# A change to a kernel

A Trainium2 kernel in raw Bass. Each change is traced through the code before it is run; then its result is given, and at the end why.

## The inputs

From the reference program:

~~~python
D_MODEL = 1024
BATCH = 1
SEQ = 256
DEPTH = 2
N_MIXERS = 2
N_MAMBA = (DEPTH + 1) // 2
N_MOBA = DEPTH // 2
SSM_EXPAND = 2
SSM_D_INNER = SSM_EXPAND * D_MODEL
SSM_HEAD_DIM = 64
SSM_HEADS = SSM_D_INNER // SSM_HEAD_DIM
SSM_GROUPS = 8
SSM_HEADS_PER_GROUP = SSM_HEADS // SSM_GROUPS
SSM_STATE = 128
SSM_CONV = 4
SSM_CHUNK = 256
SSM_CONV_DIM = SSM_D_INNER + 2 * SSM_GROUPS * SSM_STATE
SSM_IN_DIM = SSM_D_INNER + SSM_CONV_DIM + SSM_HEADS
ATTN_HEAD_DIM = 64
ATTN_HEADS = D_MODEL // ATTN_HEAD_DIM
MOBA_BLOCK = 256
MOBA_TOPK = 3
MOBA_Q_CHUNK = 16
ALIBI_MAX_BIAS = 8.0
D_FF = 2816
RMS_EPS = 1e-6
N_CONV_LAYERS = (DEPTH + N_MIXERS - 1) // N_MIXERS
N_NSA_LAYERS = DEPTH // N_MIXERS
CONV_WIDTH = 31
N_HEADS = 16
HEAD_DIM = 64
N_KV = 4
GROUP = N_HEADS // N_KV
ROT_DIM = HEAD_DIM // 4
ROPE_THETA = 500000.0
CMP_LEN = 32
CMP_STRIDE = 16
CMP_HIDDEN = 256
SEL_LEN = 64
SEL_TOPK = 16
WINDOW = 512
Q_BLOCK = 128
FFN_CONV_WIDTH = 3
EPS = 1e-6
PROJ_COLS = sum(PROJ_SIZES)
def setup_inputs(seed=0):
    out = dict(first_inputs(seed))
    for name, value in second_inputs(seed + 1).items():
        if name != "x":
            out[name + "_2"] = value
    return out
def setup_inputs(seed=0):
    import zlib
    import numpy as np
    out = dict(_drawn_inputs(seed))
    spreads = {}
    factors = {'ssm_conv_b': 6.036,
     'ssm_d': 4.882,
     'ssm_norm_w': 2.967,
     'conv_b_pw1_2': 3.838,
     'conv_ln_b_2': 4.021,
     'nsa_q_norm_2': 8.0,
     'nsa_kc_norm_2': 8.0,
     'nsa_ks_norm_2': 8.0,
     'nsa_kw_norm_2': 8.0,
     'nsa_pe_k_2': 8.0,
     'ffn_b_dw_2': 4.318}
    for name, (base, spread) in spreads.items():
        noise = np.random.default_rng([zlib.crc32(name.encode()), seed]).standard_normal(out[name].shape)
        drawn = base * np.exp(spread * noise) if base else spread * noise
        out[name] = __import__('jax').numpy.asarray(drawn.astype(out[name].dtype))
    for name, factor in factors.items():
        out[name] = (out[name] * factor).astype(out[name].dtype)
    return out
~~~

## The kernel

This version passes the check below. Parts that the changes do not touch are left out, as marked.

~~~python
from contextlib import ExitStack
import numpy as np
import concourse.bass as bass
from concourse import mybir
F32 = mybir.dt.float32
BF16 = mybir.dt.bfloat16
F32R = mybir.dt.float32r
ALU = mybir.AluOpType
ACT = mybir.ActivationFunctionType
AX_X = mybir.AxisListType.X
P = 128
L = 256
# ... lines 13 to 19 left out
SH = 32
# ... lines 21 to 25 left out
NCMP = 15
EPS = 1e-6
TRI = L + P
# ... lines 29 to 40 left out
LAYERS = [("ffn0", FSLOTS), ("ssm", 24 + 8), ("ffn1", FSLOTS), ("ffn2", FSLOTS), ("moba", 12 + 4),
          ("ffn3", FSLOTS), ("conf", 8 + 4), ("cffn0", FSLOTS), ("nsa", 10 + 4 + 4), ("cffn1", FSLOTS)]
# ... lines 43 to 61 left out
for _name, _n in [("ident", P), ("block", P), ("tri", TRI), ("mask_sq", TRI), ("mask_qk", TRI), ("dist", TRI),
# ... lines 63 to 65 left out
def constants():
# ... lines 67 to 78 left out
    put("mask_qk", np.where(ok, 0.0, -1e30))
# ... lines 80 to 98 left out
    def link(self, ins, behind=0):
# ... lines 100 to 102 left out
def build(nc, x_in, c_in, vec_in, small_in, con_in, mod_in, w_in, out):
    with ExitStack() as ctx:
# ... lines 105 to 152 left out
        w_hi = [rounded(f"w_hi{i}", a, SLOT) for i, a in enumerate(SPLIT_AT)]
        w_lo = [rounded(f"w_lo{i}", a + SLOT, SLOT) for i, a in enumerate(SPLIT_AT)]
# ... lines 155 to 160 left out
        cum_r = rounded("cum_r", at, TRI)
        sel_r = rounded("sel_r", at + TRI, SH)
        id_bf = nc.alloc_sbuf_tensor_at("id_bf", [P, P], BF16, offset=arena_at + 4 * (at + TRI + SH))
        mask_bf = nc.alloc_sbuf_tensor_at("mask_bf", [P, P], BF16, offset=arena_at + 4 * (at + TRI + 3 * SH))
        at += TRI + 5 * SH
# ... lines 166 to 178 left out
        Wd = part(at + 2 * INNER, WBUF, 2, TRI)
        assert at + 2 * INNER + WBUF * 2 * TRI <= SPLIT_AT[0]
# ... lines 181 to 192 left out
        PBUF = LAG + 1
        def pairs_of(at, n):
            return part(at, n, 2, TRI)
        PT = pairs_of(8192, 2)
        nmax = part(8192 + 4 * TRI, PBUF, 2, 2)
        psum_ = part(8192 + 4 * TRI + 4 * PBUF, PBUF, 2, 2)
        HR = nc.alloc_sbuf_tensor_at("HR", [P, KD * L + 2 * L], F32, offset=h_at)
        Pb_h = [HR[:, b * 2 * TRI:(b + 1) * 2 * TRI].rearrange("p (e t) -> p e t", e=2) for b in range(2)]
        Pb_moba = [pairs_of(9800, 2)[:, b] for b in range(2)] + Pb_h
        HEAD_START = 2
        WOVEN = ((0, 1), (2,), (3,), (4,))
        Pb_nsa = [pairs_of(0, 2)[:, b] for b in range(2)] + Pb_h
        O_hi = rounded("O_hi", 2048, KD, L)
        O_lo = rounded("O_lo", 6144, KD, L)
        H_hi_moba = rounded("H_hi_moba", 6144, KD, L)
        Hm_lo = rounded("Hm_lo", 3760, KD, LS)
        KC = part(8192, 2, L)
        VC = part(8704, 2, L)
        KC_swap, VC_swap = part(1024, 2, L), part(1536, 2, L)
        cos_g, sin_g = part(9216, L), part(9216 + L, L)
# ... lines 213 to 278 left out
        for n, (m, t0) in enumerate(CONV_POOL):
            PRODUCTS += [(n, m, tap, tap - t0) for tap in range(t0, 31)]
        used = []
        for n, (_, t0) in enumerate(CONV_POOL):
# ... lines 283 to 285 left out
        acc = ctx.enter_context(nc.psum_tensor("acc", [P, 4, 512], F32))
# ... lines 287 to 293 left out
        def cs(name, a, b):
            return con[:, CON[name] + a:CON[name] + b]
        ident = cs("ident", 0, P)
# ... lines 297 to 355 left out
        mask_done = sem("mask_done")
        max_ready = sem("max_ready")
# ... lines 358 to 373 left out
        head_used = sem("head_used")
# ... lines 375 to 426 left out
        BARE_NORMS = ("ssm", "moba", "nsa")
# ... lines 428 to 430 left out
        TURN = {"ffn0": 0, "ssm": 0, "ffn1": 2, "ffn2": 2, "moba": 2, "ffn3": 0, "conf": 0, "cffn0": 0, "nsa": 0, "cffn1": 2}
# ... lines 432 to 442 left out
        def buffer_of(n0, s):
            if n0 == AT_SLOT["ssm"] and s < 24:
                return s % 2
            if n0 == AT_SLOT["nsa"]:
# ... lines 447 to 453 left out
        def pairs_nsa():
            for j in range(KD):
                h = j // 4 * 8 + j % 4
                g = h // 4
                for b, (k, vc) in enumerate(((KS, 0), (KW, 256))):
                    yield dict(q=QR, k=k, v=V_nsa, kt=g // 2, tile=j, vcol=[vc + (g + e) * HD for e in (0, 1)], slope=None,
                               gate=h * NB + 1 + b, first=b == 0, last=b == 1, cmp=(h % 4, g))
# ... lines 461 to 519 left out
        def _(pool):
# ... lines 521 to 524 left out
            def attention(units, base, Pb, out=None):
                def low(j):
                    pool.wait_ge(ohi_ready, base["o"] + j + 1)
                    pool.tensor_tensor(O_lo[:, j, :], O[:, j, :], O_hi[:, j, :].bitcast(F32), ALU.subtract).then_inc(h_ready, 1)
                units = list(units)
                per = len(units) // KD
                for u in range(len(units) + 1):
                    if u < len(units):
                        b = u % PBUF
                        pool.wait_ge(norm_ready, base["u"] + u + 1)
                        for tt, (c0, c1) in enumerate(((0, P), (P, TRI))):
                            ins = pool.tensor_tensor(Pb[b][:, :, c0:c1], Pb[b][:, :, c0:c1],
                                                     psum_[:, b, tt, :].unsqueeze(2).to_broadcast([P, 2, c1 - c0]),
                                                     ALU.mult)
                        ins.then_inc(p_ready, 1)
                    t = u - LAG - 3
                    if t >= 0 and (t + 1) % per == 0:
                        low(t // per)
                for j in range((len(units) - LAG - 2) // per, KD):
                    low(j)
            def ssm(n0):
# ... lines 546 to 550 left out
                pool.tensor_copy(mask_bf[:, :], cs("mask_sq", 0, P)).then_inc(sel_ready, 1)
                load_mods(2 * MSLOTS + MRING, 2 * MSLOTS + 6 + MRING)
                for m in range(KI):
# ... lines 554 to 559 left out
                    if m:
# ... lines 561 to 563 left out
                        pool.tensor_tensor(sqz[:, 0, :], sqz[:, 0, :], square, ALU.add).then_inc(sqz_added, 1)
            def bare_add(sq0, square, done):
                for m in range(1, 1 + ADDED):
# ... lines 567 to 569 left out
                    pool.tensor_tensor(square(0), square(0), square(m), ALU.add).then_inc(bare_added, 1)
# ... lines 571 to 577 left out
            def ffn(name):
                i = FFNS.index(name)
                for m in range(1, 1 + FFN_ADDS):
# ... lines 581 to 583 left out
                    pool.tensor_tensor(sqr[:, 0, :], sqr[:, 0, :], sqr[:, square_at(m), :], ALU.add).then_inc(sq_added, 1)
# ... lines 585 to 594 left out
                for f in range(NF):
# ... lines 596 to 599 left out
                    pool.tensor_tensor(both, both, row.unsqueeze(1).to_broadcast([P, 2, L]), ALU.mult).then_inc(scaled_ready, 1)
# ... lines 601 to 605 left out
            def nsa(n0):
# ... lines 607 to 633 left out
                def turn(j):
# ... lines 635 to 647 left out
                    pool.tensor_tensor(to, moved, rot, ALU.add).then_inc(turned, 1)
# ... lines 649 to 701 left out
        def _(pe):
# ... lines 703 to 834 left out
            def ssm(n0):
# ... lines 836 to 878 left out
                c0 = 2 * SH
# ... lines 880 to 956 left out
            def score(a, u, base):
                both = ((0, slice(0, HD)), (1, slice(HD, P)))
                if u >= 1:
                    pe.wait_ge(mask_done, base["u"] + u)
# ... lines 961 to 967 left out
            def attention(units, base, Pb, started=0, weave=None):
                units = list(units)
                n = len(units)
                both = ((0, slice(0, HD)), (1, slice(HD, P)))
                for u in range(started, n + LAG + 1):
                    if u < n:
                        score(units[u], u, base)
                        if u < LAG:
                            for _ in range(4):
                                mm(acc[:, 3, :], zeros[:, 0:P], zeros[:, 0:1].to_broadcast([P, 512]), start=True,
                                   stop=True, skip_group_check=True)
                    if LAG <= u < n + LAG:
                        t = u - LAG
                        pe.wait_ge(p_ready, base["u"] + t + 1)
                        if t >= 1:
                            pe.wait_ge(pt_ready, base["u"] + t)
                        for e, _ in both:
                            pb = Pb[t % PBUF][:, e, :]
                            for c in range(0, TRI, P):
                                ins = pe.transpose(acc[:, 2 + e, c:c + P], pb[:, c:c + P], ident)
                        ins.then_inc(t_done, 1)
                    if u >= LAG + 1:
                        t = u - LAG - 1
                        a = units[t]
# ... lines 992 to 995 left out
                        pe.wait_ge(pt_ready, base["u"] + t + 1)
                        if a["first"] and a["tile"] >= 2:
                            pe.wait_ge(o_taken, base["o"] + a["tile"] - 1)
# ... lines 999 to 1009 left out
                        for e, _ in both:
                            v = a["vcol"][e]
                            ins = mm(dst[e][:, P:L], a["v"][:, 1, v:v + HD], PT[:, t % 2, e, L:TRI], start=False,
                                     stop=a["last"], skip_group_check=True)
                        ins.then_inc(o_done, 1)
                    if weave is not None and u >= n:
                        if u == n:
                            pe.wait_ge(mask_done, base["u"] + n)
# ... lines 1018 to 1042 left out
            def moba(n0):
                s0, f0 = state["split"], state["free"]
                units = list(pairs_moba())
                for s in range(12):
# ... lines 1047 to 1053 left out
                    for k in range(KD):
# ... lines 1055 to 1057 left out
                        for e in range(2):
                            for i, (w, x) in enumerate(((hi, H_hi_moba), (hi, H_lo), (lo, H_hi_moba))):
# ... lines 1060 to 1066 left out
                    if 12 - HEAD_START <= s + 1 < 12:
                        u = s + 1 - (12 - HEAD_START)
                        score(units[u], u, UNITS["moba"])
# ... lines 1070 to 1080 left out
                attention(units, UNITS["moba"], Pb_moba, HEAD_START, weave)
                project_parts(n0, 12, O_hi, O_lo, done=sum(len(w) for w in WOVEN), ahead=2)
            def conformer(n0):
# ... lines 1084 to 1093 left out
                def spread_both():
                    state["rcp"] += 1
                    pe.wait_ge(rcp_ready, state["rcp"])
                    for dst, r in ((stat[:, L:2 * L], rtok), (acc[:, 2, 0:L], rt1)):
                        for tt in range(2):
                            ins = mm(dst[:, tt * P:(tt + 1) * P], r[:, tt:tt + 1].to_broadcast([P, P]), ident,
# ... lines 1100 to 1133 left out
                def mean_of(m, first=False, last=False):
# ... lines 1135 to 1140 left out
                    ins = mm(gu[:, 0, 0:L], per_d[:, 0:1].to_broadcast([P, P]), CV[:, m, :], start=first, stop=last,
# ... lines 1142 to 1190 left out
            def nsa(n0):
                qk = [(0, Q), (2, Q), (4, Q), (6, Q), (0, KS), (0, KW)]
                f0, s0 = state["free"], state["split"] + 1
                units = list(pairs_nsa())
                def project(s, values=False, within={}):
                    pe.wait_ge(split_ready, s0 + SPLIT_NSA.index(s) + 1)
                    if SPLIT_NSA.index(s) >= 2:
                        pe.wait_ge(pair_free, state["free"] - 1)
                    b = buffer_of(n0, s)
                    bank, hi, lo = up[:, state["free"] % 2, :], w_hi[b], w_lo[b]
                    for k in range(KD):
                        if s == 0:
                            state["h"] += 1
                            pe.wait_ge(h_ready, state["h"])
                        if s == 1 and k == 3:
                            spread_root()
                        if k in within:
                            within[k]()
                        for e in range(2):
                            for i, (w, x) in enumerate(((hi, H_hi_nsa), (hi, H_lo), (lo, H_hi_nsa))):
                                if values:
                                    a, b = x[:, k, e * P:(e + 1) * P], w[:, k * L:(k + 1) * L]
                                else:
                                    a, b = w[:, k * L + e * P:k * L + (e + 1) * P], x[:, k, :]
                                ins = mm(bank[:, e * L:(e + 1) * L], a, b, start=(k == 0 and e == 0 and i == 0),
                                         stop=(k == KD - 1 and i == 2), skip_group_check=True)
                    ins.then_inc(slot_done, 1)
                    state["free"] += 1
                def sums():
                    state["sq"] += KD
                    for m in (0, *range(1 + ADDED, KD)):
                        if m == 0:
                            pe.wait_ge(bare_added, ADDED * (BARE_NORMS.index("nsa") + 1))
# ... lines 1224 to 1229 left out
                def head_sums(j):
                    state["sq"] += 1
                    pe.wait_ge(sq_ready, state["sq"])
                    if j == 5:
                        pe.wait_ge(head_inv, 2)
                    for i in (2 * j, 2 * j + 1):
                        for tt in range(2):
                            c = 4 * i + 2 * tt
                            ins = mm(stat[:, c:c + 2], sq12[:, i, tt * P:(tt + 1) * P], cs("block", 0, P)[:, 0:P:HD],
                                     start=(c == 0), stop=True, skip_group_check=True)
                    if j in (3, 4, 5):
                        ins.then_inc(stat_ready, 1)
                def first_scores(u):
                    pe.wait_ge(head_used, 5 + u)
                    score(units[u], u, UNITS["nsa"])
                def spread(n):
                    j = HEAD_ORDER[n]
                    pe.wait_ge(head_wide, n + 1)
                    if j == 1:
                        pe.wait_ge(hidv_ready, 1)
                    if j == 4:
                        pe.wait_ge(head_used, 4)
                    for e in range(2):
                        for tt in range(2):
                            c = 8 * j + 4 * e + 2 * tt
                            ins = pe.transpose(acc[:, j if j < 4 else j - 2, e * L + tt * P:e * L + (tt + 1) * P],
                                               inv_rep[:, c * HD:(c + 2) * HD], ident)
                    ins.then_inc(head_spread, 1)
# ... lines 1258 to 1268 left out
                def turn_compressed(s, c):
                    pe.wait_ge(hidrow_ready, c + 1)
                    bank = (acc[:, 3, :], acc[:, 1, :])[c]
                    for m in range(2):
                        at = m if (n0 + s) % RING < (n0 + s + 1) % RING else 1 - m
                        ins = mm(bank[:, L + 60 * m:L + 60 * m + 60], hid_rows[:, at * P:(at + 1) * P],
                                 cs("stack", 0, 60), start=(m == 0), stop=True, skip_group_check=True)
# ... lines 1276 to 1278 left out
                project(0)
                sums()
                project(1)
                pe.wait_ge(split_ready, s0)
                misc_wait()
                for k in range(KD):
                    for i, (x, w) in enumerate(((H_hi_nsa, wgl_hi), (H_lo, wgl_hi), (H_hi_nsa, wgl_lo))):
# ... lines 1286 to 1288 left out
                project(2)
# ... lines 1290 to 1294 left out
                project(3)
                head_sums(0)
                compress(4, 0)
                head_sums(1)
                project(6)
                turn_compressed(4, 0)
                project(7)
# ... lines 1302 to 1308 left out
                head_sums(2)
                compress(8, 1)
                pe.wait_ge(kcsq_ready, 1)
                mm(acc[:, 2, 0:30], cs("block", 0, P), sqb[:, 0:30], start=True, stop=True,
                   skip_group_check=True).then_inc(kcsum_ready, 1)
                head_sums(3)
                project(10)
                turn_compressed(8, 1)
                for n in range(4):
                    spread(n)
                project(11)
                head_sums(4)
# ... lines 1321 to 1325 left out
                                 start=(g == 0 and m == 0), stop=(m == 1), skip_group_check=True)
                ins.then_inc(vcmp_done, 1)
                pe.wait_ge(head_used, 4)
                pe.wait_ge(kdiag_ready, 1)
                for tt in range(2):
                    for j in range(KD):
                        ins = mm(acc[:, tt, j * HD:(j + 1) * HD], Q[:, j, tt * P:(tt + 1) * P],
                                 kdiag[:, (j // 4) * HD:(j // 4 + 1) * HD], start=(j == 0), stop=True,
                                 skip_group_check=True)
                ins.then_inc(cmp_scored, 1)
                project(12, values=True, within={2: lambda: spread(4), 4: lambda: head_sums(5)})
                project(13, values=True, within={1: lambda: spread(5), 3: lambda: first_scores(0),
                                                 6: lambda: first_scores(1)})
                pe.wait_ge(vcmp_ready, 1)
                pe.wait_ge(pair_free, state["free"])
                pe.wait_ge(cmp_shared, 1)
                for g in range(4):
                    for tt in range(2):
                        ins = pe.transpose(up[:, g // 2, ((g % 2) * 2 + tt) * P:((g % 2) * 2 + tt + 1) * P],
                                           pc[:, tt, g * P:(g + 1) * P], ident)
                ins.then_inc(cmp_turned, 1)
                attention(units, UNITS["nsa"], Pb_nsa, HEAD_START)
                state["split"] = s0 + SPLIT_NSA.index(14)
                project_parts(n0, 14, O_hi, O_lo)
            pe.wait_ge(setup_done, 4)
            ffn("ffn0")
            ssm(AT_SLOT["ssm"])
            ffn("ffn1")
            ffn("ffn2")
            moba(AT_SLOT["moba"])
            ffn("ffn3")
            conformer(AT_SLOT["conf"])
            ffn("cffn0")
            nsa(AT_SLOT["nsa"])
            ffn("cffn1")
        @block.scalar
        def _(act):
            state = dict(x=0, h=0, xn=0, stat=0, free=0, hid=0, silu=0, dwc=0, misc=0, aux_v=0, mod=0, spread=0)
# ... lines 1364 to 1368 left out
            def root(width, bank=stat, step=1):
                state["stat"] += 1
                state["spread"] += 1
# ... lines 1372 to 1460 left out
            def ssm(n0):
# ... lines 1462 to 1504 left out
                for s in range(BARE, 24):
# ... lines 1506 to 1524 left out
                    if c == RING + 2:
                        act.wait_ge(misc_ready, 3)
                        act.activation(cum_r[:, :], misc[:, 2 * SH:2 * SH + TRI], ACT.Copy).then_inc(aux_s, 1)
# ... lines 1528 to 1538 left out
                for j in range(KI):
                    if j >= WBUF:
                        act.wait_ge(y_done, j - WBUF + 1)
                    for e in range(2):
# ... lines 1543 to 1545 left out
                        act.activation(Wd[:, j % WBUF, e, L:TRI], acc[:, h % 2, L:TRI], ACT.Exp,
# ... lines 1547 to 1557 left out
            def raise_scores(u, base, Pb):
                act.wait_ge(max_ready, base["u"] + u + 1)
                b = u % PBUF
                for e in range(2):
                    for tt, (c0, c1) in enumerate(((0, P), (P, TRI))):
                        ins = act.activation(Pb[b][:, e, c0:c1], Pb[b][:, e, c0:c1], ACT.Exp,
                                             bias=nmax[:, b, tt, e:e + 1], accum_out=psum_[:, b, tt, e:e + 1])
                ins.then_inc(pexp_ready, 1)
            def attention(units, base, Pb, out=None, started=0):
                n = len(list(units))
                per = n // KD
                def high_out(j):
                    act.wait_ge(o_taken, base["o"] + j + 1)
                    act.activation(O_hi[:, j, :], O[:, j, :], ACT.Copy).then_inc(ohi_ready, 1)
                for u in range(started, n + LAG):
                    if u >= LAG:
                        t = u - LAG
                        act.wait_ge(t_done, base["u"] + t + 1)
                        if t >= 2:
                            act.wait_ge(o_done, base["u"] + t - 1)
                        act.activation(PT[:, t % 2, :, :], acc[:, 2:4, 0:TRI], ACT.Copy).then_inc(pt_ready, 1)
                    if u < n:
                        raise_scores(u, base, Pb)
                    if u >= n and out is not None:
                        high(out, 14 + u - n, done=out + 12 + u - n)
                    t = u - LAG - 3
                    if t >= 0 and (t + 1) % per == 0:
                        high_out(t // per)
                for j in range((n - 3) // per, KD):
                    high_out(j)
# ... lines 1588 to 1602 left out
            def bare_row(n0):
# ... lines 1604 to 1606 left out
                act.wait_ge(spread_ready, state["spread"])
# ... lines 1608 to 1620 left out
            def moba(n0):
# ... lines 1622 to 1637 left out
                for j in range(BARE, 12):
# ... lines 1639 to 1643 left out
                    if 12 - HEAD_START <= j + 1 < 12:
                        raise_scores(j + 1 - (12 - HEAD_START), UNITS["moba"], Pb_moba)
                attention(pairs_moba(), UNITS["moba"], Pb_moba, started=HEAD_START)
# ... lines 1647 to 1666 left out
            def conformer(n0):
# ... lines 1668 to 1673 left out
                for m in range(KD):
                    if m == 4:
                        state["spread"] += 1
                        act.wait_ge(spread_ready, state["spread"])
# ... lines 1678 to 1685 left out
                for i, (n, m, tap, nth) in enumerate(PRODUCTS):
# ... lines 1687 to 1724 left out
            def nsa(n0):
                base = UNITS["misc_at_nsa"]
# ... lines 1727 to 1733 left out
                def values(n, c):
# ... lines 1735 to 1740 left out
                def head_root(c0, c1):
                    state["stat"] += 1
                    act.wait_ge(stat_ready, state["stat"])
                    act.activation(inv12[:, c0:c1], stat[:, c0:c1], ACT.Sqrt, scale=1.0 / HD,
                                   bias=eps[:, 0:1]).then_inc(root_ready, 1)
                def widen(group, n0, n1):
                    act.wait_ge(head_inv, group)
                    for j in HEAD_ORDER[n0:n1]:
                        act.activation(inv_rep[:, 8 * j * HD:8 * (j + 1) * HD].rearrange("p (c d) -> p c d", c=8),
                                       inv12[:, 8 * j:8 * j + 8].unsqueeze(2).to_broadcast([P, 8, HD]), ACT.Copy,
# ... lines 1751 to 1753 left out
                act.wait_ge(spread_ready, state["spread"])
# ... lines 1755 to 1758 left out
                act.wait_ge(misc_ready, base + 1)
                act.activation(gate_rows[0:48, :], misc[0:48, 0:L], ACT.Copy).then_inc(misc_used, 1)
                act.wait_ge(misc_ready, base + 2)
# ... lines 1762 to 1789 left out
                square(4)
                split(13)
                head_root(32, 40)
                widen(2, 4, 5)
                square(5)
                head_root(40, 48)
                widen(3, 5, 6)
                act.wait_ge(cmp_shifted, 1)
                act.activation(pc, pc, ACT.Exp).then_inc(cmp_raised, 1)
                values(n0 + 12, 0)
                raise_scores(0, UNITS["nsa"], Pb_nsa)
                values(n0 + 13, L)
                raise_scores(1, UNITS["nsa"], Pb_nsa)
                act.wait_ge(cmp_turned, 1)
                act.activation(PC.rearrange("p g t -> p (g t)"), up[:, :, :].rearrange("p a t -> p (a t)"),
                               ACT.Copy).then_inc(cmp_ready, 1)
                attention(pairs_nsa(), UNITS["nsa"], Pb_nsa, out=n0, started=HEAD_START)
                split(17)
                state["h"] += KD
            act.wait_ge(c_landed, 16)
            act.activation(cact[:, :], cact[:, :], ACT.Silu).then_inc(cact_ready, 1)
            act.wait_ge(setup_done, 4)
            def gated_ffn(name):
                high(AT_SLOT[name], 0)
                high(AT_SLOT[name], 1)
                enter_ffn(name, lambda m: modsc[:, m:m + 1], mod=True)
                ffn(AT_SLOT[name])
            def plain_ffn(name, i):
# ... lines 1818 to 1845 left out
            high(AT_SLOT["nsa"], 0)
            high(AT_SLOT["nsa"], 1)
            enter_nsa()
            nsa(AT_SLOT["nsa"])
            plain_ffn("cffn1", 1)
        @block.vector
        def _(dve):
# ... lines 1853 to 1882 left out
            def mod_vectors(mod, half, shifted=False, parts=(Hs_hi, Hs_lo)):
                state["mod"] += 1
                dve.wait_ge(mod_used, MSLOTS * (mod + 1))
                dve.tensor_tensor(modv[:, :], modraw[:, mod % 2, :], v1("mod_b", mod * 24, 24),
                                  ALU.add).then_inc(mod_reduced, 1)
                dve.wait_ge(mod_reduced, mod + 1)
                link(dve.tensor_scalar(gate[:, mod % 2, :], modv[:, 16:24], half, None, ALU.mult))
                dve.scalar_tensor_tensor(out=modsc[:, :], in0=modv[:, 8:16], scalar=1.0,
                                         in1=v1("norm_g", mod * KD, KD), op0=ALU.add,
                                         op1=ALU.mult).then_inc(modvec_ready, 1)
                if shifted:
                    shift = modv[:, 0:KD].unsqueeze(2).to_broadcast([P, KD, LS - L])
# ... lines 1895 to 1897 left out
            def first_vectors(ks):
# ... lines 1899 to 1903 left out
                link(dve.tensor_tensor(*pairs, ALU.add))
                link(dve.tensor_copy(Xp[:, a:b, L:LS], modv[:, a:b].unsqueeze(2).to_broadcast([P, b - a, LS - L])))
                dve.scalar_tensor_tensor(out=modsc[:, a:b], in0=modv[:, KD + a:KD + b], scalar=1.0,
                                         in1=v1("norm_g", a, b - a), op0=ALU.add, op1=ALU.mult).then_inc(modvec_ready, 1)
# ... lines 1908 to 1922 left out
            def update(m, how):
                if isinstance(how, int):
                    ins = dve.scalar_tensor_tensor(out=X[:, m, :], in0=acc_t(m), scalar=gate[:, how, m:m + 1],
                                                   in1=X[:, m, :], op0=ALU.mult, op1=ALU.add)
                elif how == "bias":
                    dve.wait_ge(xf_ready, m + 1)
                    ins = dve.scalar_tensor_tensor(out=X[:, m, :], in0=acc_t(m), scalar=v1("b_pw2", m),
                                                   in1=X[:, m, :], op0=ALU.add, op1=ALU.add)
                else:
                    ins = dve.tensor_tensor(X[:, m, :], acc_t(m), X[:, m, :], ALU.add)
                ins.then_inc(x_ready, 1)
            def update_ffn(n0, how, then=None, enter=None, scale=None, parts=(Hs_hi, Hs_lo)):
                if n0 == 0:
                    dve.wait_ge(mod_used, 2 * MSLOTS)
                    dve.tensor_tensor(modv[:, 16:24], modraw[:, 0, 16:24], v1("mod_b", 16, 8), ALU.add).then_inc(mod_reduced, 1)
# ... lines 1938 to 1944 left out
                if then == AT_SLOT["nsa"]:
# ... lines 1946 to 1979 left out
            def ffn(n0, i=None, then=None, mod=None, how=None, enter=None, scale=None, parts=(Hs_hi, Hs_lo)):
# ... lines 1981 to 1983 left out
                def after(s, it):
# ... lines 1985 to 1987 left out
                    if f is not None:
                        o, a, b = act_buf[:, f % 2, :], cp[:, f % 2, 0, 0:L], cp[:, f % 2, 1, 0:L]
                        if i is not None:
# ... lines 1991 to 1998 left out
                            link(dve.tensor_scalar(o, a, w[2], col("ffn_db", i * NF), ALU.mult, ALU.add))
                            link(dve.scalar_tensor_tensor(out=o[:, 1:L], in0=a[:, 0:L - 1], scalar=w[1],
                                                          in1=o[:, 1:L], op0=ALU.mult, op1=ALU.add))
                            dve.scalar_tensor_tensor(out=o[:, 2:L], in0=a[:, 0:L - 2], scalar=w[0], in1=o[:, 2:L],
                                                     op0=ALU.mult, op1=ALU.add).then_inc(dwc_ready, 1)
                    if s + 3 + 6 * (it if isinstance(it, int) else 0) < FSLOTS:
                        low(n0, s + 3, it)
                    if f is not None:
# ... lines 2007 to 2009 left out
                        else:
                            ins = dve.scalar_tensor_tensor(out=o, in0=b, scalar=cp[:, f % 2, 1, L:L + 1], in1=o,
                                                           op0=ALU.add, op1=ALU.mult)
# ... lines 2013 to 2043 left out
            def ssm(n0):
                v, e, lnu, u = (soft[:, i] for i in range(4))
                dt = dtT[:, :, :]
                def heads(a):
                    return a.unsqueeze(1).to_broadcast([P, 2, SH])
                def step_front():
                    misc_wait()
                    link(dve.tensor_tensor(v, misc[:, L:L + 2 * SH].rearrange("p (a h) -> p a h", a=2),
                                           heads(v1("dt_bias", 0, SH)), ALU.add))
# ... lines 2053 to 2062 left out
                def step_middle():
                    dve.wait_ge(aux_s, 3)
                    link(dve.tensor_scalar(u, e, 1.0, -1.0, ALU.add, ALU.add))
# ... lines 2066 to 2069 left out
                def step_back():
                    link(dve.tensor_tensor(lnu, lnu, u, ALU.mult))
                    link(dve.tensor_tensor(lnu, lnu, e, ALU.add))
                    dt4 = dt.unsqueeze(2).to_broadcast([P, 2, 4, SH])
                    negA4 = negA.unsqueeze(1).unsqueeze(1).to_broadcast([P, 2, 4, SH])
                    link(dve.scalar_tensor_tensor(out=dt, in0=v, scalar=0.0, in1=lnu, op0=ALU.max, op1=ALU.add))
# ... lines 2076 to 2085 left out
                for s in range(BARE, 24):
# ... lines 2087 to 2094 left out
                    if c < 16:
                        dve.wait_ge(lead_ready, c + 1)
                        for tap in range(1, 4):
                            for t in range(2):
                                o = XBC[:, 2 * c + t, tap:L]
                                ins = dve.scalar_tensor_tensor(out=o, in0=up[:, s % 2, t * L:(t + 1) * L - tap],
                                                               scalar=v1("conv_w", (3 - tap) * 32 + 2 * c + t), in1=o,
                                                               op0=ALU.mult, op1=ALU.add)
# ... lines 2103 to 2117 left out
                    if c == RING + 2:
# ... lines 2119 to 2121 left out
                        dve.tensor_tensor(cum_r[SH:2 * SH, :], misc[SH:2 * SH, 2 * SH:2 * SH + TRI],
# ... lines 2123 to 2126 left out
                def weights(j):
# ... lines 2128 to 2130 left out
                    cb = acc[:, 2 + (j // 2) % 2, 0:TRI].unsqueeze(1).to_broadcast([P, 2, TRI])
                    dve.tensor_tensor(Wd[:, j % WBUF, :, :], Wd[:, j % WBUF, :, :], cb, ALU.mult).then_inc(w_ready, 1)
                def scale_x(n):
                    dve.wait_ge(xt_ready, n + 1)
                    dve.tensor_tensor(
                        XT[:, :, n * L:(n + 1) * L].rearrange("p a (h c) -> p a h c", c=HD),
                        misc[:, :].rearrange("p (a h c) -> p a h c", a=2, c=HD),
                        dtT[:, 0:2, 4 * n:4 * n + 4].unsqueeze(3).to_broadcast([P, 2, 4, HD]),
                        ALU.mult).then_inc(xt_used, 1)
                def skip(m):
# ... lines 2141 to 2143 left out
                    dve.scalar_tensor_tensor(out=Yt[:, m % YBUF, :], in0=XBC[:, m, :], scalar=v1("ssm_d", m),
                                             in1=up[:, m % 2, 0:L], op0=ALU.mult, op1=ALU.add).then_inc(y_free, 1)
# ... lines 2146 to 2198 left out
            def normalise(a, t, base):
                b = t % PBUF
                dve.wait_ge(pexp_ready, base["u"] + t + 1)
                ins = dve.reciprocal(psum_[:, b], psum_[:, b])
                if a["gate"] is not None:
                    link(ins)
                    c = a["gate"]
                    ins = dve.tensor_tensor(psum_[:, b], psum_[:, b], gates[:, :, c:c + 4 * NB + 1:4 * NB], ALU.mult)
                ins.then_inc(norm_ready, 1)
            def mask(a, u, base, Pb):
                b = u % PBUF
                dve.wait_ge(score_ready, base["u"] + u + 1)
                if u >= PBUF:
                    dve.wait_ge(t_done, base["u"] + u - PBUF + 1)
                if a["slope"] is not None:
                    for e in range(2):
                        ins = dve.scalar_tensor_tensor(out=Pb[b][:, e, :], in0=cs("dist", 0, TRI),
                                                       scalar=a["slope"][e], in1=acc[:, e, 0:TRI], op0=ALU.mult,
                                                       op1=ALU.add)
                else:
                    ins = dve.tensor_tensor(Pb[b], acc[:, 0:2, 0:TRI],
                                            cs("mask_qk", 0, TRI).unsqueeze(1).to_broadcast([P, 2, TRI]), ALU.add)
                ins.then_inc(mask_done, 1)
                dve.wait_ge(mask_done, base["u"] + u + 1)
                dve.tensor_reduce(nmax[:, b, 0, :], Pb[b][:, :, 0:P], AX_X, ALU.max, negate=True)
                dve.tensor_reduce(nmax[:, b, 1, :], Pb[b][:, :, P:TRI], AX_X, ALU.max,
                                  negate=True).then_inc(max_ready, 1)
            def attention(units, base, Pb, out=None, started=0):
                units = list(units)
                n = len(units)
                def take(t):
                    a = units[t]
                    if a["last"]:
                        dve.wait_ge(o_done, base["u"] + t + 1)
                        dve.tensor_copy(O[:, a["tile"], :], up[:, a["tile"] % 2, 0:L]).then_inc(o_taken, 1)
                for u in range(started, n + LAG + 2):
                    if u < n:
                        a = units[u]
                        mask(a, u, base, Pb)
                    if 1 <= u <= n:
                        normalise(units[u - 1], u - 1, base)
                    if u >= LAG + 2:
                        take(u - LAG - 2)
                    if n <= u < n + 3 and out is not None:
                        low(out, 14 + u - n, nth=SPLIT_NSA.index(14 + u - n))
# ... lines 2244 to 2248 left out
            def bare_take(s, dst, scale):
                state["shift"] += 1
                dve.wait_ge(shiftc_ready, state["shift"])
                dve.scalar_tensor_tensor(out=dst, in0=bare_at[s][:, :, 0:L], scalar=scale,
                                         in1=row.unsqueeze(1).to_broadcast([P, 2, L]), op0=ALU.mult,
                                         op1=ALU.mult).then_inc(pair_free, 1)
            def bare_norm(hi, behind=None):
# ... lines 2256 to 2260 left out
                for m in range(KD):
                    state["raw"] += 1
                    dve.wait_ge(raw_ready, state["raw"])
                    dve.scalar_tensor_tensor(out=H_lo[:, m, :], in0=H[:, m, :], scalar=modv[:, m:m + 1],
                                             in1=hi[:, m, :].bitcast(F32), op0=ALU.add, op1=ALU.subtract).then_inc(h_ready, 1)
# ... lines 2266 to 2269 left out
            def moba(n0):
# ... lines 2271 to 2279 left out
                units = list(pairs_moba())
                for s in range(5, 14):
                    u = s - (14 - HEAD_START)
                    if u >= 0:
                        mask(units[u], u, UNITS["moba"], Pb_moba)
                    if u >= 1:
                        normalise(units[u - 1], u - 1, UNITS["moba"])
# ... lines 2287 to 2290 left out
                attention(units, UNITS["moba"], Pb_moba, started=HEAD_START)
# ... lines 2292 to 2296 left out
            def conformer(n0):
# ... lines 2298 to 2310 left out
                def scale_glu(m):
# ... lines 2312 to 2316 left out
                    dve.tensor_tensor(glu_in[:, :, :], banks[m % 4].rearrange("p (a t) -> p a t", a=2),
                                      row.unsqueeze(1).to_broadcast([P, 2, L]), ALU.mult).then_inc(glu_scaled, 1)
                def glu(m):
                    state["silu"] += 1
                    dve.wait_ge(silu_ready, state["silu"])
                    dve.scalar_tensor_tensor(out=UP[:, m, 30:30 + L], in0=glu_in[:, 0, :], scalar=v1("b_pw1", m),
                                             in1=glu_in[:, 1, :], op0=ALU.add, op1=ALU.mult).then_inc(glu_ready, 1)
                ready = [(at, scale_glu, m) for m, at in enumerate(SCALE_AT)]
                ready += [(at + 3 if m else 0, glu, m) for m, at in enumerate(SCALE_AT)]
                ready.sort(key=lambda r: (r[0], r[2]))
                done = 0
                for m in CONV_DVE:
                    own = DVE_TAPS[m]
                    for tap in range(own):
# ... lines 2331 to 2335 left out
                        if tap == 0:
# ... lines 2337 to 2339 left out
                            ins = dve.tensor_scalar(part_sum, UP[:, m, 0:L], v1("w_dw", m), v1("b_dw", m), ALU.mult,
                                                    ALU.add)
# ... lines 2342 to 2346 left out
                        else:
                            ins = dve.scalar_tensor_tensor(out=CV[:, m, :] if tap == own - 1 else part_sum,
                                                           in0=UP[:, m, tap:tap + L],
                                                           scalar=v1("w_dw", tap * KD + m), in1=part_sum,
                                                           op0=ALU.mult, op1=ALU.add)
# ... lines 2352 to 2355 left out
                    ins = dve.tensor_tensor(CV[:, m, :], CV[:, m, :], acc[:, 2, L:2 * L], ALU.add)
                    if m == 6:
                        link(ins)
                        dve.wait_ge(diag_done, 1)
                        ins = dve.tensor_tensor(CV[:, m, :], CV[:, m, :], acc[:, 1, 0:L], ALU.add)
                    if m == 5:
                        link(ins)
                        dve.wait_ge(pool_added, pool_adds(3))
                        ins = dve.tensor_tensor(CV[:, m, :], CV[:, m, :], pool_five, ALU.add)
# ... lines 2365 to 2368 left out
                for m in (4, 6):
                    dve.wait_ge(sq_ready, SQ_AT["cffn0"] - KD + m + 2)
                    dve.tensor_tensor(H[:, m, :], H[:, m, :], H[:, m + 1, :], ALU.add).then_inc(pair_added, 1)
# ... lines 2372 to 2383 left out
            def nsa(n0):
                def split(s):
                    low(n0, s, nth=SPLIT_NSA.index(s))
                state["misc"] = UNITS["misc_at_nsa"] + 2
# ... lines 2388 to 2395 left out
                def head_norm_pair(n):
                    j = HEAD_ORDER[n]
                    dve.wait_ge(head_spread, n + 1)
                    dve.wait_ge(turned, max(4, j + 1))
                    inv = acc[:, j if j < 4 else j - 2, :].rearrange("p (a t) -> p a t", a=2)
                    v = QR[:, 2 * j:2 * j + 2, :] if j < 4 else (KS, KW)[j - 4]
                    ins = dve.tensor_tensor(v, v, inv, ALU.mult)
                    if j < 4:
                        v = Q[:, 2 * j:2 * j + 2, :]
                        ins = dve.scalar_tensor_tensor(out=v, in0=v, scalar=v1(gains[j]), in1=inv, op0=ALU.mult,
                                                       op1=ALU.mult)
                    ins.then_inc(head_used, 1)
                def take(i, s, dst):
# ... lines 2409 to 2411 left out
                    dve.tensor_tensor(dst, up[:, i % 2, :].rearrange("p (a t) -> p a t", a=2),
                                      row2.unsqueeze(1).to_broadcast([P, 2, L]), ALU.mult).then_inc(pair_free, 1)
# ... lines 2414 to 2451 left out
                for m in range(2):
                    for g in range(4):
                        ins = dve.tensor_copy(hr[:, m, g, :, 0:NCMP],
                                              hc[:, m, g, :].unsqueeze(1).to_broadcast([P, 4, NCMP]))
                ins.then_inc(hidr_ready, 1)
                for n in range(4):
                    head_norm_pair(n)
# ... lines 2459 to 2466 left out
                for tt in range(2):
                    add = cs("cmp_add", tt * 32, tt * 32 + NCMP).unsqueeze(1).unsqueeze(1).to_broadcast([P, 2, 4, NCMP])
                    for half in range(2):
                        link(dve.tensor_tensor(
                            p3[:, tt].rearrange("p (a b r) n -> p a b r n", a=2, b=2)[:, :, half, :, 0:NCMP],
                            acc[:, tt, :].rearrange("p (a r b n) -> p a r b n", a=2, r=4, b=2)[:, :, :, half, 0:NCMP],
                            add, ALU.add))
                link(dve.tensor_reduce(s3, p3[:, :, :, 0:NCMP], AX_X, ALU.max))
                link(dve.tensor_scalar(s3, s3, -1e29, None, ALU.max))
                dve.tensor_tensor(p3[:, :, :, 0:NCMP], p3[:, :, :, 0:NCMP], s3.unsqueeze(3).to_broadcast([P, 2, AH, NCMP]),
                                  ALU.subtract).then_inc(cmp_shifted, 1)
                head_norm_pair(4)
                inverses(5, 6)
                head_norm_pair(5)
                units = list(pairs_nsa())
                mask(units[0], 0, UNITS["nsa"], Pb_nsa)
                dve.wait_ge(cmp_raised, 1)
                link(dve.tensor_reduce(s3, p3[:, :, :, 0:NCMP], AX_X, ALU.add))
                link(dve.tensor_scalar(st32[:, 0, :], st32[:, 0, :], 1e-30, None, ALU.max))
                link(dve.reciprocal(st32[:, 0, :], st32[:, 0, :]))
                g3 = gates.rearrange("p a (h b) -> p a h b", b=NB)[:, :, :, 0]
                dve.tensor_tensor(s3, s3, g3, ALU.mult).then_inc(cmp_weighed, 1)
                mask(units[1], 1, UNITS["nsa"], Pb_nsa)
                normalise(units[0], 0, UNITS["nsa"])
                state["free"] += 10
                attention(units, UNITS["nsa"], Pb_nsa, out=n0, started=HEAD_START)
                split(17)
                state["split"] += len(SPLIT_NSA)
                update_slots(n0 + 14, 2, "plain", AT_SLOT["cffn1"], ffn_gain(1))
            dve.memset(ones[:, :], 1.0).then_inc(setup_done, 1)
            dve.memset(eps[:, :], EPS).then_inc(setup_done, 1)
            dve.memset(per_d[:, :], 1.0 / D).then_inc(setup_done, 1)
            dve.memset(zeros[:, :], 0.0).then_inc(setup_done, 1)
            dve.wait_ge(cact_ready, 1)
            for i in range(GATE_SLOT):
                fold(0, i)
                if i == 1:
# ... lines 2504 to 2512 left out
            shift = modv[:, 0:KD].unsqueeze(2).to_broadcast([P, KD, LS - L])
# ... lines 2514 to 2531 left out
            ffn(AT_SLOT["cffn0"], i=0, then=AT_SLOT["nsa"], how="plain", scale=lambda m: v1("mix_g", KD + m),
                parts=(H_hi_nsa, H_lo))
            nsa(AT_SLOT["nsa"])
            ffn(AT_SLOT["cffn1"], i=1, how="plain")
XR = {"end": 10 * KD}
UNITS = {
    "moba": dict(u=0, o=0),
    "nsa": dict(u=KD, o=KD),
    "misc_at_nsa": 3,
}
def kernel(x, c, norm_g, mod_w, mod_b, ffn_w_gate, ffn_w_up, ffn_w_down, ssm_w_in, ssm_conv_w, ssm_conv_b,
# ... lines 2543 to 2606 left out
    stream = {
# ... lines 2608 to 2615 left out
        "nsa": nsa_slots(1, 2) + nsa_q[0:2] + wide(ktiles(nsa_ck_w1_2[0]), P) + nsa_q[2:4] + wide(ktiles(nsa_cv_w1_2[0]), P)
# ... lines 2617 to 2634 left out
~~~

## The check

Each version is built for the chip and then run in the instruction-level simulator with its race detector on. The run must end, and the outputs must be finite and agree with the reference within bounds. A version can fail by a data race, a semaphore race, a deadlock, NaN or inf, wrong values, a read of memory that it has not written, or a refusal by the build. The simulator fills memory that was never written with NaN and refuses most reads of bytes that still belong to an earlier tile.

## Change 1, to the kernel above

~~~diff
--- before.py
+++ after.py
@@ -2216,8 +2216,14 @@
                                                        scalar=a["slope"][e], in1=acc[:, e, 0:TRI], op0=ALU.mult,
                                                        op1=ALU.add)
                 else:
-                    ins = dve.tensor_tensor(Pb[b], acc[:, 0:2, 0:TRI],
-                                            cs("mask_qk", 0, TRI).unsqueeze(1).to_broadcast([P, 2, TRI]), ALU.add)
+                    for e in range(2):
+                        for tt, (c0, c1) in enumerate(((0, P), (P, TRI))):
+                            ins = dve.tensor_tensor_reduce(Pb[b][:, e, c0:c1], acc[:, e, c0:c1], cs("mask_qk", c0, c1), -1.0,
+                                                           3e38, ALU.add, ALU.min, nmax[:, b, tt, e:e + 1])
+                    ins.then_inc(mask_done, 1)
+                    dve.wait_ge(mask_done, base["u"] + u + 1)
+                    dve.tensor_copy(psum_[:, b, 0, 0:1], nmax[:, b, 0, 0:1]).then_inc(max_ready, 1)
+                    return
                 ins.then_inc(mask_done, 1)
                 dve.wait_ge(mask_done, base["u"] + u + 1)
                 dve.tensor_reduce(nmax[:, b, 0, :], Pb[b][:, :, 0:P], AX_X, ALU.max, negate=True)
~~~

### Trace

1. The diff has one hunk, in the DVE `mask` helper, in the `else` arm taken when `a["slope"] is None`.
   - Removed on that path: one `tensor_tensor` over both heads, and the two `tensor_reduce(..., ALU.max, negate=True)`, now skipped by `return`.
   - Added: four `tensor_tensor_reduce` per unit. They read `acc[:, e, c0:c1]` (PSUM banks 0 and 1) and `mask_qk`, and write `Pb[b]` and `nmax[:, b, tt, e:e+1]`.
   - Moved: `mask_done` is incremented by the last of the four, and `max_ready` by a new `tensor_copy` into `psum_[:, b, 0, 0:1]`.

2. Which units use it? `pairs_nsa` yields `slope=None`, with KD = 8 tiles times 2, so 16 units, and `base["u"]` = 8. `mask` tests for a slope, but the body of `pairs_moba` is left out. NSA alone is enough to exercise the new arm.

3. Semaphore counts. At u=0 the last reduce takes `mask_done` to 9, and the wait is `base["u"] + u + 1` = 9. At u=8 both are 17; at u=15 both are 24. `max_ready` rises once per unit through the copy, and ACT waits `base["u"] + u + 1`. The PE waits `mask_done` before the next score, so `acc[:, 0:2]` is not overwritten before the four reads. Counts close.

4. Do the reduces write `nmax` before ACT reads it? The four outputs are (tt=0,e=0), (1,0), (0,1), (1,1), which fill all of `nmax[:, b]`. The DVE queue is FIFO, and the increment sits on the last reduce; the DVE then waits for it before the copy releases `max_ready`. The accumulator read belongs to the instruction as the Trainium skill page "VectorE: DVE Perf Modes" describes it. Closed.

5. Does the copy into `psum_` collide? ACT overwrites `psum_[:, b, tt, e]` through `accum_out` only after `max_ready`, so the copied value is discarded. Old readers of slot b are `normalise` and the pool multiply for unit u − PBUF. `t_done` for that unit follows `p_ready`, which follows the multiply, and `if u >= PBUF: dve.wait_ge(t_done, ...)` covers it. For the first units, `psum_` starts at 8192+1536+4·PBUF, past `sin_g`, which ends at 9728. Earlier users of that region are in part left out. No fault is shown here.

6. Operand legality. Each reduce has one PSUM tensor and one SBUF tensor, within the limit of one PSUM input. The output is fp32 SBUF and 3e38 is within fp32 range. The builder's signature for `tensor_tensor_reduce` is not printed; the positional order reads as scale −1.0, seed 3e38, `op0` add, `op1` min, accumulator output.

7. What value lands in `Pb`? The old arm stored s + mask and put −max(s + mask) in `nmax`. A min-reduction seeded with 3e38 yields −max only if the reduced stream is −(s + mask). Is −1.0 applied to the elementwise result, or only to the accumulator? The instruction has one elementwise result, which is both written and folded; that is the natural reading. Then `Pb` holds −(s + mask). The Trainium skill does not say where the scale enters.

8. Follow that reading into ACT: `act.activation(Pb..., Pb..., ACT.Exp, bias=nmax[...])` has no scale argument, so it computes exp(Pb + nmax). A forbidden key has mask −1e30, so `Pb` = +1e30. `nmax` is −max over the allowed scores, of ordinary size. The argument is about 1e30 and exp overflows to inf. `accum_out` becomes inf, `dve.reciprocal` gives 0, and the pool's `Pb * psum_` gives inf · 0 = NaN. `mask_qk` is built by `np.where(ok, 0.0, -1e30)`, so causal blocks contain such entries from unit 0 onward.

9. The other readings. If the scale multiplies `in0` before the add, the stream is −s + mask, and the min is about −1e30. Then exp underflows to 0 in every element, the sum is 0 and its reciprocal is inf, so 0 · inf is NaN. Only if −1.0 touched the accumulator path alone would `Pb` stay s + mask and `nmax` be −max, which would leave the softmax unchanged. Nothing printed supports that special path.

10. Correction of the signs elsewhere: does any later line undo the negation? `raise_scores` is unchanged, as are `normalise` and the pool multiply. None negates.

11. Weighing: ordering and counts hold, so a race or deadlock is unlikely. The certain-on-every-schedule concern is the sign of the stored scores, which turns the −1e30 mask into +1e30 before Exp. A build refusal of the instruction is a smaller possibility, and a pass needs the accumulator-only scale. The forecast is inf and then NaN in the first NSA unit.

Verdict before the run: it produces NaN or inf (chance of passing: 20 in 100).

### Result

The version produced NaN or inf.

~~~text
NonfiniteError: dt.float32@arena_set:[[24000, 128], [1, 128]]_acted has 8133 nonfinite elements, 49.639892578125%
~~~

## Trying a fix

Steps 7 and 8 found it. The 8133 nonfinite elements in a 128 by 128 `_acted` block are about its 8128 masked entries, raised from +1e30 as predicted. Stored scores are negated while `nmax` is not; `raise_scores` must negate them for NSA alone, keeping the fused reduction.

~~~diff
--- before.py
+++ after.py
@@ -1562,5 +1562,7 @@
                     for tt, (c0, c1) in enumerate(((0, P), (P, TRI))):
                         ins = act.activation(Pb[b][:, e, c0:c1], Pb[b][:, e, c0:c1], ACT.Exp,
-                                             bias=nmax[:, b, tt, e:e + 1], accum_out=psum_[:, b, tt, e:e + 1])
+                                             bias=nmax[:, b, tt, e:e + 1],
+                                             scale=-1.0 if base is UNITS["nsa"] else 1.0,
+                                             accum_out=psum_[:, b, tt, e:e + 1])
                 ins.then_inc(pexp_ready, 1)
             def attention(units, base, Pb, out=None, started=0):
~~~

With scale −1.0 the activation computes exp(s + mask − max), so masked entries give 0 and each row has a 1. MoBA keeps 1.0, which is right if all its units carry a slope; that is likely, since the message's block starts at offset 0, where `Pb_nsa` begins, after MoBA ran. No count or buffer changes. The remaining risk is a fault in later units, such as the copy into `psum_`, that the overflow hid. Chance of passing: 88 in 100.

The patched version passed the check.

The run confirms the negated reading for the fused NSA arm; it was not run on a chip. The patch cures the fault and gives up no part of the change. "must negate them" is too strong: scale 1.0 with a max fold, then a negation of `nmax`, would also fit the code. "the message's block starts at offset 0" is a reading, since the message prints no offset. That all MoBA units carry a slope was a guess at left-out lines. "while `nmax` is not" is wrong as worded: `nmax` holds −max, a negated maximum, as it did before the change. The count 8128 = 128 · 127 / 2 takes the block to be causal, since the lines that build `ok` are left out, and the five further nonfinite elements are not explained by it.

## Why change 1 failed

The rule is code arithmetic: the sign stored in `Pb`, the sign of `nmax` and the scale of `ACT.Exp` have to agree. That the −1.0 reaches the stored tile is shown by the runs. Before the change, `tensor_tensor` stored s + mask, and `negate=True` touched only the maximum. On a chip (not run) a negated `Pb` would favour forbidden keys, so this is more than a checker objection, provided the chip scales as the simulator does.

The trace in hindsight. The forecast was right, and steps 7 and 8 decided it. Step 7 chose where the scale enters as "the natural reading", a guess; the result settles it, since both readings in step 9 leave masked entries finite at Exp, and the patched version passes by negating inside Exp.

Step 4 is false: "The accumulator read belongs to the instruction". The page calls an op that also writes out its accumulator two instructions, the main one and an accumulator read.

Step 9 is false: "exp underflows to 0 in every element". In a causal 128 by 128 block, which the count 8128 assumes, 127 of the 128 rows hold a masked key; the last holds none and keeps an ordinary minimum.

The failing run stopped at Exp, so step 8's later NaN was not reached. Steps 2 and 5 rested partly on left-out lines.

To carry over. When separate add and negated-max instructions are fused into one with a scale of -1.0, check whether the stored tile is negated as well as the reduction, and carry a masked −1e30 entry through the next Exp.
